# A change to a kernel

A Trainium2 kernel in Tile for eight cores. Each change is traced through the code before it is run; then its result is given, and at the end why.

## The inputs

From the reference program:

~~~python
D_MODEL = 1024
BATCH = 1
SEQ = 512
DEPTH = 2
N_MIXERS = 2
SSD_EXPAND = 2
D_INNER = SSD_EXPAND * D_MODEL
HEAD_DIM = 64
N_SSD_HEADS = D_INNER // HEAD_DIM
N_SSD_GROUPS = 4
HEADS_PER_GROUP = N_SSD_HEADS // N_SSD_GROUPS
D_STATE = 128
SSD_CONV = 4
CHUNK = 128
D_XBC = D_INNER + 2 * N_SSD_GROUPS * D_STATE
D_IN_PROJ = D_INNER + D_XBC + N_SSD_HEADS
DT_MIN = 1e-3
DT_MAX = 1e-1
A_MIN = 1.0
A_MAX = 16.0
POOL_WINDOWS = (2, 4, 8, 16)
N_POOL_GROUPS = len(POOL_WINDOWS)
POOL_GROUP_DIM = D_MODEL // N_POOL_GROUPS
D_FF = 2816
FFN_CONV = 3
EPS = 1e-6
kernel_name = 'hybrid_ssd_pool_convffn_trunk'
~~~

The reference program's inputs, by name, type and shape, before any split over the cores:

~~~text
x: bfloat16 [1, 512, 1024]
ssd_w_in: bfloat16 [1, 1024, 5152]
ssd_conv_w: bfloat16 [1, 4, 3072]
ssd_conv_b: bfloat16 [1, 3072]
ssd_dt_bias: bfloat16 [1, 32]
ssd_a_log: bfloat16 [1, 32]
ssd_d: bfloat16 [1, 32]
ssd_norm_w: bfloat16 [1, 2048]
ssd_w_out: bfloat16 [1, 2048, 1024]
pool_w: bfloat16 [1, 4, 256, 256]
pool_scale: bfloat16 [1, 1024]
ffn_w_up: bfloat16 [2, 1024, 5632]
ffn_conv_w: bfloat16 [2, 3, 5632]
ffn_conv_b: bfloat16 [2, 5632]
ffn_w_down: bfloat16 [2, 2816, 1024]
norm_mix_pre: bfloat16 [2, 1024]
norm_mix_post: bfloat16 [2, 1024]
norm_ffn_pre: bfloat16 [2, 1024]
norm_ffn_post: bfloat16 [2, 1024]
~~~

## The kernel

This version passes the check below. Parts that the changes do not touch are left out, as marked.

~~~python
import ml_dtypes
import numpy as np
import concourse.bass as bass
from concourse import mybir
BF = mybir.dt.bfloat16
F32 = mybir.dt.float32
ACT = mybir.ActivationFunctionType
OP = mybir.AluOpType
NH = 2
SEQ, D = 512, 1024
TH = SEQ // NH
TC = TH // 8
NCH = TH // 128
EPS = 1e-6
FB = [(0, 128), (128, 128), (256, 96)]
WINDOWS = (2, 4, 8, 16)
NP = 2
NB = 8 // NP
def input_shard_spec():
    return {
        "ssd_w_out": (None, ("core_a", "core_b", "hbm"), None),
        "ffn_w_down": (None, ("core_a", "core_b", "hbm"), None),
    }
# ... lines 24 to 43 left out
def kernel(tc, ins, outs):
# ... lines 45 to 60 left out
    G = [list(range(8))]
    n_sems = 64
    with tc.sbuf_pool(name="cst", bufs=1) as cp, \
# ... lines 64 to 66 left out
        def mm_tile():
            return mmp.tile([128, 512], F32, name="mm", tag="mm")
        def ms_tile():
            return msp.tile([128, 512], F32, name="ms", tag="ms")
        spid = nc.sync.partition_id()
        gpid = nc.gpsimd.partition_id()
        cb = cp.tile([128, 3, 128], BF, name="cb")
        nc.scalar.dma_start(out=cb[:], in_=c_bf[:, :, :])
        idf = cp.tile([128, 128], F32, name="idf")
        ident, mstrict, mtri = cb[:, 0, :], cb[:, 1, :], cb[:, 2, :]
        nc.scalar.preload_act_table_set("natural_log_exp_and_others")
        TO = NH * TC
        xown = cp.tile([TO, D], BF, name="xown")
        for h in range(NH):
            nc.sync.dma_start(out=xown[TC * h:TC * (h + 1), :], in_=x[0, bass.ds(spid * TC + h * TH, TC), :])
        prow = cp.tile([72, 128], BF, name="prow")
        names = ["norm_mix_pre", "norm_mix_post", "norm_ffn_pre", "norm_ffn_post"]
        nc.scalar.dma_start(out=prow[0:16, :], in_=ins["norm_mix_pre"][:, :].rearrange("l (b p) -> (l b) p", p=128))
        win = cp.tile([128, 8, 772], BF, name="win")
        wi = ins["ssd_w_in"]
        hv = cp.tile([128, 12], BF, name="hv")
        crow = cp.tile([5, 512], BF, name="crow")
        cw, cbi = ins["ssd_conv_w"], ins["ssd_conv_b"]
        def load_in(c0, start, n):
            nc.sync.dma_start(out=win[:, :, c0:c0 + n],
                              in_=wi[0, :, bass.ds(start, n)].rearrange("(k p) c -> p k c", p=128))
        def load_hv(eng, pid, i, nm):
            eng.dma_start(out=hv[:, 4 * i:4 * i + 4], in_=ins[nm][0, bass.ds(pid * 4, 4)].partition_broadcast(128))
        segs = lambda pid: ((0, pid * 256, 256), (256, (pid // 2) * 128 + 2048, 128), (384, (pid // 2) * 128 + 2560, 128))
        apid = nc.scalar.partition_id()
        for c0, st, n in segs(gpid):
            nc.gpsimd.dma_start(out=crow[0:4, c0:c0 + n], in_=cw[0, :, bass.ds(st, n)])
        for c0, st, n in segs(apid):
# ... lines 100 to 109 left out
        nrow = cp.tile([1, 256], BF, name="nrow")
# ... lines 111 to 115 left out
        frow = cp.tile([16, 352], BF, name="frow")
# ... lines 117 to 122 left out
        wout = cp.tile([128, 2, D], BF, name="wout")
        nc.sync.dma_start(out=wout[:], in_=ins["ssd_w_out"][0].rearrange("(k p) c -> p k c", p=128))
        wup, wdn = [], []
        wpool = cp.tile([128, 8, 256], BF, name="wpool")
        bown = cp.tile([TC, NH, 4, TC], BF, name="bown")
        bhalo = cp.tile([128, NH, 4, TC], BF, name="bhalo")
        bprev = cp.tile([128, NH, 4, TC], BF, name="bprev") if NH > 1 else None
        for l in range(2):
            wu = cp.tile([128, 8, 704], BF, name=f"wup{l}")
# ... lines 132 to 136 left out
            wd = cp.tile([128, 3, D], BF, name=f"wdn{l}")
# ... lines 138 to 142 left out
            if l == 0:
                nc.sync.dma_start(out=wpool[:], in_=ins["pool_w"][0].rearrange("g (k p) d -> p (g k) d", p=128))
                nc.sync.dma_start(out=bown[:], in_=c_own[bass.ds(spid, 1)].rearrange("o h p g t -> p (o h) (g t)"))
                nc.sync.dma_start(out=bhalo[:], in_=c_halo[bass.ds(spid, 1)].rearrange("o h p g t -> p (o h) (g t)"))
                if NH > 1:
                    nc.sync.dma_start(out=bprev[:], in_=c_prev[bass.ds(spid, 1)].rearrange("o h p g t -> p (o h) (g t)"))
        onesb = cp.tile([128, 128], BF, name="onesb")
        nc.vector.memset(onesb[:], 1.0)
        mhalf = cp.tile([64, 4], F32, name="mhalf")
        nc.vector.memset(mhalf[:], -0.5)
        onesf = cp.tile([64, 128], F32, name="onesf")
        nc.vector.memset(onesf[:], 1.0)
        pcol = cp.tile([128, 72], F32, name="pcol")
        ccol = cp.tile([128, 4, 5], F32, name="ccol")
        fcol = cp.tile([128, 3, 16], F32, name="fcol")
        W = {"mix_pre": 0, "mix_post": 16, "ffn_pre": 32, "ffn_post": 48, "pool_scale": 64}
        def bcT(ap, n):
            return ap.unsqueeze(2).to_broadcast([ap.shape[0], ap.shape[1], n])
        def wc(nm, l=0):
            o = W[nm] + 8 * l
            return pcol[:, o:o + 8]
        ps = ms_tile()
        pb = ps[:].bitcast(BF)
        nc.tensor.transpose(pb[:, 0:16], prow[0:16, :], ident[0:16, 0:16])
        nc.vector.tensor_copy(pcol[:, 0:16], pb[:, 0:16])
        mixw = pcol[:, 0:8]
        junk = wk.tile([TO, D], BF, name="junk", tag="junk", bufs=1)
        ss = cp.tile([TO, 1], F32, name="ss")
        nc.scalar.activation(junk[:], xown[:], ACT.Square, accum_out=ss[:])
        rs = cp.tile([TO, 1], F32, name="rs")
        nc.scalar.activation(rs[:], ss[:], ACT.Ln, bias=EPS, scale=1.0 / D)
        nc.scalar.activation(rs[:], rs[:], ACT.Exp, scale=-0.5)
        xn = wk.tile([TO, D], BF, name="xn", tag="junk2", bufs=1)
        nc.vector.tensor_scalar(xn[:], xown[:], rs[:, 0:1], None, OP.mult)
        ps = mm_tile()
        pb = ps[:].bitcast(BF)[:, 0:8 * TO].rearrange("p (b t) -> p b t", b=8)
        for b in range(8):
            nc.tensor.transpose(pb[:, b, :], xn[:, 128 * b:128 * (b + 1)], ident[0:TO, 0:TO])
        hown = cp.tile([128, NH, 8, TC], BF, name="hown")
        for h in range(NH):
            nc.vector.tensor_tensor(hown[:, h], pb[:, :, TC * h:TC * h + TC], bcT(mixw, TC), OP.mult)
        ps = mm_tile()
        pb = ps[:].bitcast(BF)[:, 0:8 * TO].rearrange("p (b t) -> p b t", b=8)
        for b in range(8):
            nc.tensor.transpose(pb[:, b, :], xown[:, 128 * b:128 * (b + 1)], ident[0:TO, 0:TO])
        xo = []
        for h in range(NH):
            xx = cp.tile([128, 8, TC], F32, name=f"xo{h}")
            nc.scalar.activation(xx[:], pb[:, :, TC * h:TC * h + TC], ACT.Copy)
            xo.append(xx)
        cdiag = cp.tile([128, 4, 5, 128], BF, name="cdiag")
        dcol = cp.tile([128, 2], F32, name="dcol")
        ddiag = cp.tile([128, 2, 128], BF, name="ddiag")
        fdiag = cp.tile([128, 2, 2, 3, 128], BF, name="fdiag")
        pcomb = cp.tile([128, 8], F32, name="pcomb")
        PE_BLK = [(0, 2), (1, 2)]
        def prep_conv():
            ps = ms_tile()
            pb = ps[:].bitcast(BF)
            for b in range(4):
                nc.tensor.transpose(pb[:, 6 * b:6 * b + 5], crow[0:5, 128 * b:128 * b + 128], ident[0:5, 0:5])
            nc.vector.tensor_copy(ccol[:], pb[:, 0:24].rearrange("p (b j) -> p b j", b=4)[:, :, 0:5])
            for b in range(4):
                for j in range(5):
                    nc.vector.tensor_scalar(cdiag[:, b, j, :], ident, ccol[:, b, j:j + 1], 0.5, OP.mult, OP.mult)
            hd = hv[:, 8:12].rearrange("p (b e) -> p b e", e=2)
            nc.vector.tensor_copy(dcol[0:64, :], hd[0:64, :, 0])
            nc.vector.tensor_copy(dcol[64:128, :], hd[64:128, :, 1])
            for b in range(2):
                nc.vector.tensor_scalar(ddiag[:, b, :], ident, dcol[:, b:b + 1], None, OP.mult)
        def ftap(b, i, l, j, n):
            o = 6 * i + 3 * l + j
            return fcol[0:n, b, o:o + 1]
        def fbias(b, i, l, n):
            o = 12 + 2 * i + l
            return fcol[0:n, b, o:o + 1]
        def prep_rest():
            ps = ms_tile()
            pb = ps[:].bitcast(BF)
            nc.tensor.transpose(pb[:, 0:72], prow[0:72, :], ident[0:72, 0:72])
            nc.vector.tensor_copy(pcol[:, 16:72], pb[:, 16:72])
            ncol = wk.tile([128, 2], F32, name="ncol", tag="ncol")
            for k in range(2):
                nc.tensor.transpose(pb[:, 256 + 2 * k:257 + 2 * k], nrow[0:1, 128 * k:128 * k + 128], ident[0:1, 0:1])
                nc.vector.tensor_copy(ncol[:, k:k + 1], pb[:, 256 + 2 * k:257 + 2 * k])
            for b, (f0, fn) in enumerate(FB):
                nc.tensor.transpose(pb[0:fn, 128 + 16 * b:144 + 16 * b], frow[:, f0:f0 + fn], ident[0:16, 0:16])
                nc.vector.tensor_copy(fcol[0:fn, b, :], pb[0:fn, 128 + 16 * b:144 + 16 * b])
            for l in range(2):
                for q, (i, b) in enumerate(PE_BLK):
                    n = FB[b][1]
                    for j in range(3):
                        nc.vector.tensor_scalar(fdiag[0:n, l, q, j, 0:n], ident[0:n, 0:n], ftap(b, i, l, j, n), None, OP.mult)
            for k in range(2):
                nc.vector.tensor_scalar(wout[:, k, :], wout[:, k, :], ncol[:, k:k + 1], 0.5, OP.mult, OP.mult)
            nc.vector.tensor_tensor(pcomb[:], wc("pool_scale"), wc("mix_post", 1), OP.mult)
        rsv, agv = {}, {}
        shared = []
        for h in range(NH):
            for p in range(NP):
                rt = cp.tile([128, 8, NB, TC], BF, name=f"rs_{h}{p}")
                at = cp.tile([128, 8, NB, TC], BF, name=f"ag_{h}{p}")
                for st in ("in", "mix", "f0", "f1"):
                    rsv[st, h, p] = rt
                    agv[st, h, p] = at
                shared += [rt[:], at[:]]
        ssr, hrv, fin = [], [], []
        for h in range(NH):
            a = cp.tile([TC, 8, 1], F32, name=f"ssr{h}")
            b_ = cp.tile([128, D], BF, name=f"hr{h}")
            c = nc.dram_tensor(f"fin{h}", [8 * TC, D], BF)
# ... lines 254 to 257 left out
        with tc.collective(replica_groups=G, shared_outs=shared, sems=n_sems) as cc:
            si = [0]
            def nsem():
                si[0] += 1
                return cc.sems[si[0] - 1]
            def send(dst, src, **kw):
                s = nsem()
                n = cc.remote_dma_broadcast_einops(dst, src, remote_sem=s, **kw)
                return (s, n, dst)
            def wait(hd_):
                s, n, dst = hd_
                cc.wait_inc(s, n, acquire=[dst])
            def P(d):
                return ("pe", d)
            def L(d):
                return ("lat", d)
            def stat(sq):
                p1 = ms_tile()
                for b in range(8):
                    nc.tensor.matmul(p1[0:TC, 0:1], sq[:, b, :], onesb[:, 0:1], start=b == 0, stop=b == 7)
                sb = wk.tile([TC, 1], F32, name="st_s", tag="st_s")
                nc.vector.tensor_scalar(sb[:], p1[0:TC, 0:1], 1.0 / D, EPS, OP.mult, OP.add)
                r = wk.tile([TC, 1], BF, name="st_r", tag="st_r")
                nc.gpsimd.tensor_tensor(r[:], sb[:], mhalf[0:TC, 0:1], OP.pow)
                yield L(1.3)
                p2 = ms_tile()
                nc.tensor.matmul(p2[:, 0:TC], r[:, 0:1].to_broadcast([TC, 128]), ident[0:TC, 0:TC], start=True, stop=True)
                return p2[:, 0:TC].unsqueeze(1)
            def postnorm(h, S, w, sq_src=None, out_bf=None):
                sq = wk.tile([128, 8, TC], BF, name="sq", tag="sq", bufs=3)
                nc.scalar.activation(sq[:], S if sq_src is None else sq_src, ACT.Square)
                mw = wk.tile([128, 8, TC], F32, name="mw", tag="mw", bufs=4)
                nc.vector.tensor_tensor(mw[:], S, bcT(w, TC), OP.mult)
                yield L(0.5)
                r = yield from stat(sq)
                nc.vector.tensor_tensor(mw[:], mw[:], r.to_broadcast([128, 8, TC]), OP.mult)
                dst = xo[h] if out_bf is None else out_bf
                nc.vector.tensor_tensor(dst[:], xo[h][:], mw[:], OP.add)
            def prenorm(h, w, out, pieces):
                sq = wk.tile([128, 8, TC], BF, name="sq2", tag="sq", bufs=3)
                nc.scalar.activation(sq[:], xo[h][:], ACT.Square)
                xw = wk.tile([128, 8, TC], F32, name="xw", tag="mw", bufs=4)
                nc.vector.tensor_tensor(xw[:], xo[h][:], bcT(w, TC), OP.mult)
                yield L(1.2)
                r = yield from stat(sq)
                n = 8 // pieces
                for p in range(pieces):
                    S_ = slice(n * p, n * p + n)
                    nc.vector.tensor_tensor(out[:, S_], xw[:, S_], r.to_broadcast([128, n, TC]), OP.mult)
            def rs_piece(st, h, p, src):
                return send(rsv[st, h, p][:], src[:], rearrange="R p S f g -> S p R f g")
            def evac(b, dst, ps):
                sv = ps[:, 0:TH].rearrange("p (s t) -> p s t", s=8)
                if b % 2 == 0:
                    nc.scalar.activation(dst, sv, ACT.Copy)
                else:
                    nc.vector.tensor_copy(dst, sv)
            def rs_send(st, h, lhs, rhs, early):
                K = len(rhs)
                hs = []
                for p in range(NP):
                    src = wk.tile([128, 8, NB, TC], BF, name="rssrc", tag="rssrc", bufs=4)
                    pss = []
                    e = early if p == 0 else 0
                    if e:
                        for b in range(NB):
                            ps = mm_tile()
                            pss.append(ps)
                            for k in range(e):
                                nc.tensor.matmul(ps[:, 0:TH], lhs(k, NB * p + b), rhs[k], start=k == 0, stop=False)
                        yield P(0.131 * e * NB)
                    for b in range(NB):
                        ps = pss[b] if e else mm_tile()
                        for k in range(e, K):
                            nc.tensor.matmul(ps[:, 0:TH], lhs(k, NB * p + b), rhs[k], start=k == 0, stop=k == K - 1)
                        evac(b, src[:, :, b, :], ps)
                        yield P(0.131 * (K - e))
                    hs.append(rs_piece(st, h, p, src))
                return hs
            def rs_recv(st, h, hs, scale=None):
                yield L(1.6)
                acc = mm_tile()[:, 0:8 * TC].rearrange("p (b t) -> p b t", b=8)
                for p in range(NP):
                    rt = rsv[st, h, p]
                    wait(hs[p])
                    src = rt
                    if scale is not None:
                        src = wk.tile([128, 8, NB, TC], BF, name="rsc", tag="rsc")
                        nc.vector.tensor_tensor(src[:], rt[:], scale.unsqueeze(2).to_broadcast([128, 8, NB, TC]), OP.mult)
                        yield L(0.7)
                    for r in range(8):
                        nc.tensor.matmul(acc[:, NB * p:NB * (p + 1), :], ident, src[:, r], start=r == 0, stop=r == 7)
                    yield P(0.55)
                return acc
            def ag_send(st, h, hb):
                return [send(agv[st, h, p][:], hb[:, NB * p:NB * (p + 1), :], repeat="R p f g -> S p R f g")
                        for p in range(NP)]
            def ag_wait(st, h, hs):
                for p in range(NP):
                    wait(hs[p])
                return [agv[st, h, k // NB][:, :, k % NB, :] for k in range(8)]
            pre = {}
            carry = cp.tile([128, 256], F32, name="carry")
            carryb = cp.tile([128, 256], BF, name="carryb")
            def halo_init(tile_, prev_tile, n, hl):
                if prev_tile is None:
                    nc.vector.memset(tile_[0:n, 0:hl], 0.0)
                else:
                    nc.vector.tensor_copy(tile_[0:n, 0:hl], prev_tile[0:n, TH:TH + hl])
            dtx = cp.tile([128, 4, 4], F32, name="dtx")
            dta = cp.tile([128, 4, 4], F32, name="dta")
            dt = cp.tile([128, 4, 4], F32, name="dt")
            aexp = cp.tile([128, 4], F32, name="aexp")
            adt = cp.tile([128, 4, 4], BF, name="adt")
            def dtproj(h):
                n = NCH
                S_ = slice(h * n, (h + 1) * n)
                pt = ms_tile()
                for k in range(8):
                    nc.tensor.matmul(pt[0:4, 0:TH], win[:, k, 768:772], agv["in", h, k // NB][:, :, k % NB, :],
                                     start=k == 0, stop=k == 7)
                dtt = wk.tile([4, TH], F32, name="dtt", tag="dtt")
                nc.vector.tensor_copy(dtt[:], pt[0:4, 0:TH])
                ps = ms_tile()
                for t in range(n):
                    nc.tensor.transpose(ps[:, 4 * t:4 * t + 4], dtt[:, 128 * t:128 * t + 128], idf[0:4, 0:4])
                nc.vector.tensor_tensor(dtx[:, S_], ps[:, 0:4 * n].rearrange("p (c h) -> p c h", c=n),
                                        hv[:, 0:4].unsqueeze(1).to_broadcast([128, n, 4]), OP.add)
                nc.scalar.activation(dta[:, S_], dtx[:, S_], ACT.Abs)
                nc.scalar.activation(dta[:, S_], dta[:, S_], ACT.Exp, scale=-1.0)
                nc.scalar.activation(dta[:, S_], dta[:, S_], ACT.Ln, bias=1.0)
                nc.vector.scalar_tensor_tensor(dt[:, S_], dtx[:, S_], 0.0, dta[:, S_], OP.max, OP.add)
                nc.vector.scalar_tensor_tensor(adt[:, S_], dt[:, S_], -1.0, aexp[:].unsqueeze(1).to_broadcast([128, n, 4]),
                                               OP.mult, OP.mult)
            def inproj(h, rhs, hook=None):
                zs = wk.tile([128, 2, TH], BF, name="zs", tag="zs", bufs=NH)
                cv = wk.tile([128, 4, TH], BF, name="cv", tag="cv", bufs=NH)
                def conv(b):
                    pt = pre[b, h]
                    ps2 = mm_tile()
                    for j in range(4):
                        nc.tensor.matmul(ps2[:, 0:TH], cdiag[:, b, j, :], pt[:, j:j + TH], start=j == 0, stop=False)
                    nc.tensor.matmul(ps2[:, 0:TH], cdiag[:, b, 4, :], onesb[:, 0:1].to_broadcast([128, TH]), start=False, stop=True)
                    th = wk.tile([128, TH], BF, name="th", tag="th")
                    nc.scalar.activation(th[:], ps2[:, 0:TH], ACT.Tanh)
                    nc.vector.scalar_tensor_tensor(cv[:, b, :], th[:], 1.0, ps2[:, 0:TH], OP.add, OP.mult)
                for b in range(6):
                    ps = mm_tile()
                    c0 = 256 + 128 * b if b < 4 else 128 * (b - 4)
                    for k in range(8):
                        nc.tensor.matmul(ps[:, 0:TH], win[:, k, c0:c0 + 128], rhs[k], start=k == 0, stop=k == 7)
                    if b < 4:
                        pt = cp.tile([128, TH + 3], BF, name=f"pre{b}_{h}")
                        halo_init(pt, pre.get((b, h - 1)), 128, 3)
                        pre[b, h] = pt
                        nc.scalar.activation(pt[:, 3:3 + TH], ps[:, 0:TH], ACT.Copy)
                    else:
                        th = wk.tile([128, TH], BF, name="thz", tag="th")
                        nc.scalar.activation(th[:], ps[:, 0:TH], ACT.Tanh, scale=0.5)
                        nc.vector.scalar_tensor_tensor(zs[:, b - 4, :], th[:], 1.0, ps[:, 0:TH], OP.add, OP.mult)
                    yield P(1.05)
                    if b == 1 and hook is not None:
                        hook()
                    if 2 <= b < 5:
                        conv(b - 2)
                        yield P(0.65)
                    if b == 4:
                        conv(3)
                        yield P(0.65)
                return zs, cv
            def ssd(h, zs, cv):
                yg = wk.tile([128, 2, TH], BF, name="yg", tag="yg", bufs=NH)
                st = {}
                def s1(c):
                    gc = h * NCH + c
                    L_ = slice(128 * c, 128 * (c + 1))
                    bank = ms_tile()
                    tp = bank[:, 0:192].bitcast(BF)
                    q = bank[:, 256:512]
                    lm = wk.tile([128, 4, 128], BF, name="lm", tag="lm")
                    nc.vector.tensor_tensor(lm[:], mstrict.unsqueeze(1).to_broadcast([128, 4, 128]),
                                            adt[:, gc, :].unsqueeze(2).to_broadcast([128, 4, 128]), OP.mult)
                    for b in range(3):
                        nc.tensor.transpose(tp[:, 128 * b:128 * b + 128], cv[:, b, L_], ident)
                    nc.tensor.matmul(q[:, 0:128], cv[:, 2, L_], cv[:, 3, L_], start=True, stop=True)
                    nc.tensor.matmul(q[:, 128:132], mstrict, adt[:, gc, :], start=True, stop=True)
                    nc.tensor.matmul(q[:, 132:136], onesb[:], adt[:, gc, :], start=True, stop=True)
                    dps = mm_tile()
                    for j in range(4):
                        nc.tensor.matmul(dps[:, 128 * j:128 * j + 128], lm[:, j, :], mtri, start=True, stop=True)
                    sm = wk.tile([128, 8], F32, name="sm", tag="sm")
                    nc.scalar.activation(sm[:], q[:, 128:136], ACT.Exp)
                    le = wk.tile([128, 4, 128], BF, name="le", tag="le")
                    nc.scalar.activation(le[:].rearrange("p h l -> p (h l)"), dps[:], ACT.Exp)
                    xdt = wk.tile([128, 256], BF, name="xdt", tag="xdt")
                    dtb = dt[:, gc, :].unsqueeze(2).to_broadcast([128, 4, 64])
                    nc.vector.tensor_tensor(xdt[:].rearrange("p (h q) -> p h q", h=4),
                                            tp[:, 0:256].rearrange("p (h q) -> p h q", h=4), dtb, OP.mult)
                    cbm = wk.tile([128, 128], BF, name="cbm", tag="cbm")
                    nc.vector.tensor_tensor(cbm[:], q[:, 0:128], mtri, OP.mult)
                    bn = None
                    if gc < 3:
                        bn = wk.tile([128, 128], BF, name="bn", tag="bn")
                        nc.scalar.activation(bn[:], tp[:, 256:384], ACT.Copy)
                    st[c] = [sm, le, xdt, cbm, bn]
                def s2(c):
                    gc = h * NCH + c
                    L_ = slice(128 * c, 128 * (c + 1))
                    sm, le, xdt, cbm, bn = st[c]
                    cs = None
                    if gc > 0:
                        aps = mm_tile()
                        for j in range(4):
                            nc.tensor.matmul(aps[:, 128 * j:128 * j + 128],
                                             adt[:, gc, j:j + 1].to_broadcast([128, 128]), mtri, start=True, stop=True)
                        ea = wk.tile([128, 4, 128], BF, name="ea", tag="ea")
                        nc.scalar.activation(ea[:].rearrange("p h l -> p (h l)"), aps[:], ACT.Exp)
                    xe = None
                    if gc < 3:
                        xe = wk.tile([128, 256], BF, name="xe", tag="xe")
                        nc.vector.tensor_tensor(xe[:].rearrange("p (h q) -> p h q", h=4),
                                                xdt[:].rearrange("p (h q) -> p h q", h=4),
                                                sm[:, 0:4].unsqueeze(2).to_broadcast([128, 4, 64]), OP.mult)
                    M = wk.tile([128, 4, 128], BF, name="M", tag="M")
                    nc.vector.tensor_tensor(M[:], le[:], cbm[:].unsqueeze(1).to_broadcast([128, 4, 128]), OP.mult)
                    if gc > 0:
                        cs = wk.tile([128, 4, 128], BF, name="cs", tag="cs")
                        nc.vector.tensor_tensor(cs[:], ea[:], cv[:, 3, L_].unsqueeze(1).to_broadcast([128, 4, 128]), OP.mult)
                    st[c] += [M, cs, xe]
                def s3(c):
                    gc = h * NCH + c
                    L_ = slice(128 * c, 128 * (c + 1))
                    sm, le, xdt, cbm, bn, M, cs, xe = st[c]
                    first, last = gc == 0, gc == 3
                    yp = mm_tile()
                    for b in range(2):
                        o = yp[:, 256 * b:256 * b + 256]
                        nc.tensor.matmul(o, ddiag[:, b, :], cv[:, b, L_].unsqueeze(1).to_broadcast([128, 2, 128]),
                                         start=True, stop=False)
                        if not first:
                            nc.tensor.matmul(o, carryb[:, 128 * b:128 * b + 128], cs[:, 2 * b:2 * b + 2, :], start=False, stop=False)
                        nc.tensor.matmul(o, xdt[:, 128 * b:128 * b + 128], M[:, 2 * b:2 * b + 2, :], start=False, stop=True)
                    if not last:
                        stp = mm_tile()
                        nc.tensor.matmul(stp[:, 0:256], bn[:], xe[:], start=True, stop=True)
                        if first:
                            nc.vector.tensor_copy(carry[:], stp[:, 0:256])
                        else:
                            c3 = carry[:].rearrange("p (h q) -> p h q", h=4)
                            nc.vector.tensor_tensor(c3, c3, sm[:, 4:8].unsqueeze(2).to_broadcast([128, 4, 64]), OP.mult)
                            nc.vector.tensor_tensor(carry[:], carry[:], stp[:, 0:256], OP.add)
                        nc.scalar.activation(carryb[:], carry[:], ACT.Copy)
                    yv = yp[:].rearrange("p (b e l) -> p b e l", b=2, e=2)
                    for e in range(2):
                        P_ = slice(64 * e, 64 * e + 64)
                        nc.vector.tensor_tensor(yg[P_, :, L_], yv[P_, :, e, :], zs[P_, :, L_], OP.mult)
                    sq = wk.tile([128, 2, 128], BF, name="ysq", tag="ysq")
                    nc.scalar.activation(sq[:], yg[:, :, L_], ACT.Square)
                    st[c].append(sq)
                for c in range(NCH):
                    s1(c)
# ... lines 519 to 528 left out
                yield L(0.6)
                p1 = ms_tile()
                for s_ in range(8):
                    c, o = divmod(TC * s_, 128)
                    sq = st[c][-1]
                    for b in range(2):
                        nc.tensor.matmul(p1[0:TC, s_:s_ + 1], sq[:, b, o:o + TC], onesb[:, 0:1], start=b == 0, stop=b == 1)
                ssn = wk.tile([TC, 8], F32, name="ssn", tag="ssn")
                nc.vector.tensor_copy(ssn[:], p1[0:TC, 0:8])
# ... lines 538 to 540 left out
            def mix_scale(h, hss):
                wait(hss)
                s8 = ssr[h][:].rearrange("p s f -> p (s f)").rearrange("p (g e) -> p g e", e=2)
                s4 = wk.tile([TC, 4], F32, name="s4", tag="s4")
                nc.vector.tensor_tensor(s4[:], s8[:, :, 0], s8[:, :, 1], OP.add)
                nc.vector.tensor_scalar(s4[:], s4[:], 0.25 / 512, EPS, OP.mult, OP.add)
                r4 = wk.tile([TC, 4], F32, name="r4", tag="r4")
                nc.gpsimd.tensor_tensor(r4[:], s4[:], mhalf[0:TC, :], OP.pow)
                yield L(1.3)
                dg = wk.tile([TC, 4, TC], BF, name="dg4", tag="dg4")
                nc.vector.tensor_tensor(dg[:], ident[0:TC, 0:TC].unsqueeze(1).to_broadcast([TC, 4, TC]),
                                        r4[:].unsqueeze(2).to_broadcast([TC, 4, TC]), OP.mult)
                yield L(0.4)
                p2 = ms_tile()
                nc.tensor.matmul(p2[:, 0:4 * TC], onesb[0:TC, :], dg[:].rearrange("p g t -> p (g t)"), start=True, stop=True)
                rb = wk.tile([128, 4, 2, TC], BF, name="rb", tag="rb")
                nc.vector.tensor_copy(rb[:], p2[:, 0:4 * TC].rearrange("p (g t) -> p g t", g=4).unsqueeze(2).to_broadcast([128, 4, 2, TC]))
                return rb[:].rearrange("p g e t -> p (g e) t")
            fpre = {}
            def ffn_up(l, h, rhs):
                hid = wk.tile([128, 3, TH], BF, name="hid", tag="hid", bufs=NH)
                sgs = {}
                def mms(b, i, ps, k0, k1):
                    f0, n = FB[b]
                    for k in range(k0, k1):
                        nc.tensor.matmul(ps[0:n, 0:TH], wup[l][:, k, 352 * i + f0:352 * i + f0 + n], rhs[k],
                                         start=k == 0, stop=k == 7)
                def post(b, i, ps):
                    f0, n = FB[b]
                    pt = wk.tile([128, TH + 2], BF, name="fpre", tag=f"fpre{b}{i}", bufs=NH)
                    halo_init(pt, fpre.get((l, b, i, h - 1)), n, 2)
                    fpre[l, b, i, h] = pt
                    nc.scalar.activation(pt[0:n, 2:2 + TH], ps[0:n, 0:TH], ACT.Copy)
                    if (i, b) in PE_BLK:
                        return
                    v = wk.tile([128, TH], F32, name="vacc", tag="vacc")
                    nc.vector.tensor_scalar(v[0:n, :], pt[0:n, 0:TH], ftap(b, i, l, 0, n), fbias(b, i, l, n), OP.mult, OP.add)
                    nc.vector.scalar_tensor_tensor(v[0:n, :], pt[0:n, 1:1 + TH], ftap(b, i, l, 1, n), v[0:n, :], OP.mult, OP.add)
                    vb = wk.tile([128, TH], BF, name="vb", tag="vb", bufs=5)
                    nc.vector.scalar_tensor_tensor(vb[0:n, :], pt[0:n, 2:2 + TH], ftap(b, i, l, 2, n), v[0:n, :], OP.mult, OP.add)
                    sgs[b, i] = vb
                def gate(b):
                    n = FB[b][1]
                    sg = wk.tile([128, TH], BF, name="sg", tag="sg", bufs=4)
                    nc.scalar.activation(sg[0:n, :], sgs[b, 0][0:n, :], ACT.Silu)
                    sgs[b, 0] = sg
                def mul(b):
                    n = FB[b][1]
                    nc.vector.tensor_tensor(hid[0:n, b, :], sgs[b, 1][0:n, :], sgs[b, 0][0:n, :], OP.mult)
                def pconv(b, i):
                    n = FB[b][1]
                    pt = fpre[l, b, i, h]
                    q = PE_BLK.index((i, b))
                    ps2 = mm_tile()
                    for j in range(3):
                        nc.tensor.matmul(ps2[0:n, 0:TH], fdiag[0:n, l, q, j, 0:n], pt[0:n, j:j + TH], start=j == 0, stop=j == 2)
                    if i == 0:
                        sg = wk.tile([128, TH], BF, name="sg", tag="sg", bufs=4)
                        nc.scalar.activation(sg[0:n, :], ps2[0:n, 0:TH], ACT.Silu, bias=fbias(b, i, l, n))
                        sgs[b, 0] = sg
                    else:
                        nc.vector.scalar_tensor_tensor(hid[0:n, b, :], ps2[0:n, 0:TH], fbias(b, i, l, n), sgs[b, 0][0:n, :],
                                                       OP.add, OP.mult)
                g, v = mm_tile(), mm_tile()
                for p in range(NP):
                    mms(0, 0, g, NB * p, NB * p + NB)
# ... lines 607 to 611 left out
                for b in (1, 2):
                    for i in range(2):
                        ps = mm_tile()
                        mms(b, i, ps, 0, 8)
                        post(b, i, ps)
# ... lines 617 to 619 left out
                        elif b == 1:
                            pass
                        if b == 2 and i == 1:
                            pconv(2, 0)
                        yield P(1.05)
                return hid, lambda: pconv(2, 1)
            def ffn_down(l, h, hid, tail):
                lhs = lambda k, b: wdn[l][0:FB[k][1], k, 128 * b:128 * b + 128]
                rhs = [hid[0:FB[k][1], k, :] for k in range(3)]
                K = 3
                hs = []
                st = f"f{l}"
                for p in range(NP):
                    src = wk.tile([128, 8, NB, TC], BF, name="rssrc", tag="rssrc", bufs=4)
# ... lines 634 to 642 left out
                    for b in range(NB):
                        k0 = 2 if b in pss else 0
                        ps = pss[b] if b in pss else mm_tile()
                        for k in range(k0, K):
                            nc.tensor.matmul(ps[:, 0:TH], lhs(k, NB * p + b), rhs[k], start=k == 0, stop=k == K - 1)
                        evac(b, src[:, :, b, :], ps)
                        yield P(0.131 * (K - k0))
                    hs.append(rs_piece(st, h, p, src))
                return hs
            def pool_mix(h):
                u = wk.tile([128, 8, TC], BF, name="ub", tag="hb", bufs=4)
                yield from prenorm(h, wc("mix_pre", 1), u, 1)
                yield L(0.4)
                tp = ms_tile()[0:TC, :].bitcast(BF)
                for b in range(8):
                    nc.tensor.transpose(tp[:, 128 * b:128 * b + 128], u[:, b, :], ident)
                un = wk.tile([TC, D], BF, name="un", tag="un")
# ... lines 660 to 663 left out
                yield L(2.4)
                mx = mm_tile()[:, 0:8 * TC].rearrange("p (b t) -> p b t", b=8)
                for b in range(8):
                    C = slice(128 * b, 128 * b + 128)
                    nc.tensor.matmul(mx[:, b, :], un[:, C], bown[:, h, b // 2, :], start=True, stop=False)
                    if h > 0:
                        nc.tensor.matmul(mx[:, b, :], hrv[h - 1][:, C], bprev[:, h, b // 2, :], start=False, stop=False)
                    nc.tensor.matmul(mx[:, b, :], hrv[h][:, C], bhalo[:, h, b // 2, :], start=False, stop=True)
                mb = wk.tile([128, 8, TC], BF, name="mb", tag="mb")
                nc.scalar.activation(mb[:], mx, ACT.Copy)
                yield P(0.6)
                yield L(0.5)
                S = mm_tile()[:, 0:8 * TC].rearrange("p (b t) -> p b t", b=8)
# ... lines 677 to 681 left out
                ms = wk.tile([128, 8, TC], F32, name="msc", tag="msc", bufs=1)
                nc.vector.tensor_tensor(ms[:], S, bcT(wc("pool_scale"), TC), OP.mult)
                yield P(0.5)
                yield from postnorm(h, S, pcomb[:], sq_src=ms[:])
            def finish_half(h, S):
                xb = wk.tile([128, 8, TC], BF, name="xb", tag="hb", bufs=4)
                yield from postnorm(h, S, wc("ffn_post", 1), out_bf=xb)
                yield L(0.8)
                tp = ms_tile()[0:TC, :].bitcast(BF)
                for b in range(8):
                    nc.tensor.transpose(tp[:, 128 * b:128 * b + 128], xb[:, b, :], ident)
                on = wk.tile([TC, D], BF, name="on", tag="un")
                nc.vector.tensor_copy(on[:, 0:512], tp[:, 0:512])
                nc.scalar.activation(on[:, 512:1024], tp[:, 512:1024], ACT.Copy)
                hd_ = send(fin[h][:, :], on[:], repeat="R p f -> S (R p) f")
                wait(hd_)
                nc.sync.dma_start(out=out[0, h * TH:(h + 1) * TH, :], in_=fin[h][:, :])
            def stream(h, rhs):
                if h == 0:
                    def hook():
                        dtproj(1)
                        nc.scalar.preload_act_table_set("exp_and_others")
                    dtproj(0)
                    zs, cv = yield from inproj(0, rhs, hook)
                    prep_rest()
                else:
                    yield L(6.0)
                    zs, cv = yield from inproj(1, rhs)
                yg, hss = yield from ssd(h, zs, cv)
                hs = yield from rs_send("mix", h, lambda k, b: wout[:, k, 128 * b:128 * b + 128],
                                        [yg[:, 0, :], yg[:, 1, :]], 0)
                sc = yield from mix_scale(h, hss)
                S = yield from rs_recv("mix", h, hs, scale=sc)
                yield from postnorm(h, S, wc("mix_post", 0))
                for l in range(2):
                    hb = wk.tile([128, 8, TC], BF, name="hb", tag="hb", bufs=4)
                    yield from prenorm(h, wc("ffn_pre", l), hb, NP)
                    hs = ag_send(f"f{l}", h, hb)
                    rhs = ag_wait(f"f{l}", h, hs)
                    yield L(1.9)
                    hid, tail = yield from ffn_up(l, h, rhs)
                    hs = yield from ffn_down(l, h, hid, tail)
                    S = yield from rs_recv(f"f{l}", h, hs)
                    if l == 0:
                        yield from postnorm(h, S, wc("ffn_post", 0))
                        yield from pool_mix(h)
                    else:
                        yield from finish_half(h, S)
            E = mybir.EngineType
            with tc.manual_schedule(engines={E.PE, E.Activation, E.DVE, E.Pool}):
                hs = [ag_send("in", h, hown[:, h]) for h in range(NH)]
                nc.scalar.activation(aexp[:], hv[:, 4:8], ACT.Exp)
                prep_conv()
                rin = [ag_wait("in", h, hs[h]) for h in range(NH)]
                gens = [stream(h, rin[h]) for h in range(NH)]
                clock = [0.0] * NH
                pe = 0.0
                live = list(range(NH))
                while live:
                    h = min(live, key=lambda q: (clock[q], q))
                    try:
                        kind, d = next(gens[h])
                    except StopIteration:
                        live.remove(h)
                        continue
                    if kind == "pe":
                        pe = max(pe, clock[h]) + d
                        clock[h] = pe
                    else:
                        clock[h] += d
~~~

## The check

Each version is built for the chip and then run in the instruction-level simulator with its race detector on. The run must end, and the outputs must be finite and agree with the reference within bounds. A version can fail by a data race, a semaphore race, a deadlock, NaN or inf, wrong values, a read of memory that it has not written, or a refusal by the build. The simulator fills memory that was never written with NaN and refuses most reads of bytes that still belong to an earlier tile. Tile gives a tile its slot at its first write; tiles of one tag take their slots in the order in which the code first writes them, while other ready work may be reordered; a deadlock over slots is found when the kernel is built.

## Change 1, to the kernel above

~~~diff
--- before.py
+++ after.py
@@ -195,6 +195,7 @@
         ddiag = cp.tile([128, 2, 128], BF, name="ddiag")
         fdiag = cp.tile([128, 2, 2, 3, 128], BF, name="fdiag")
         pcomb = cp.tile([128, 8], F32, name="pcomb")
+        ncol_ = cp.tile([128, 2], F32, name="ncol")
         PE_BLK = [(0, 2), (1, 2)]
         def prep_conv():
             ps = ms_tile()
@@ -221,7 +222,7 @@
             pb = ps[:].bitcast(BF)
             nc.tensor.transpose(pb[:, 0:72], prow[0:72, :], ident[0:72, 0:72])
             nc.vector.tensor_copy(pcol[:, 16:72], pb[:, 16:72])
-            ncol = wk.tile([128, 2], F32, name="ncol", tag="ncol")
+            ncol = ncol_
             for k in range(2):
                 nc.tensor.transpose(pb[:, 256 + 2 * k:257 + 2 * k], nrow[0:1, 128 * k:128 * k + 128], ident[0:1, 0:1])
                 nc.vector.tensor_copy(ncol[:, k:k + 1], pb[:, 256 + 2 * k:257 + 2 * k])
@@ -233,9 +234,10 @@
                     n = FB[b][1]
                     for j in range(3):
                         nc.vector.tensor_scalar(fdiag[0:n, l, q, j, 0:n], ident[0:n, 0:n], ftap(b, i, l, j, n), None, OP.mult)
+            nc.vector.tensor_tensor(pcomb[:], wc("pool_scale"), wc("mix_post", 1), OP.mult)
+        def prep_wout():
             for k in range(2):
-                nc.vector.tensor_scalar(wout[:, k, :], wout[:, k, :], ncol[:, k:k + 1], 0.5, OP.mult, OP.mult)
-            nc.vector.tensor_tensor(pcomb[:], wc("pool_scale"), wc("mix_post", 1), OP.mult)
+                nc.vector.tensor_scalar(wout[:, k, :], wout[:, k, :], ncol_[:, k:k + 1], 0.5, OP.mult, OP.mult)
         rsv, agv = {}, {}
         shared = []
         for h in range(NH):
@@ -389,7 +391,7 @@
                 nc.vector.scalar_tensor_tensor(dt[:, S_], dtx[:, S_], 0.0, dta[:, S_], OP.max, OP.add)
                 nc.vector.scalar_tensor_tensor(adt[:, S_], dt[:, S_], -1.0, aexp[:].unsqueeze(1).to_broadcast([128, n, 4]),
                                                OP.mult, OP.mult)
-            def inproj(h, rhs, hook=None):
+            def inproj(h, rhs, hooks):
                 zs = wk.tile([128, 2, TH], BF, name="zs", tag="zs", bufs=NH)
                 cv = wk.tile([128, 4, TH], BF, name="cv", tag="cv", bufs=NH)
                 def conv(b):
@@ -416,8 +418,8 @@
                         nc.scalar.activation(th[:], ps[:, 0:TH], ACT.Tanh, scale=0.5)
                         nc.vector.scalar_tensor_tensor(zs[:, b - 4, :], th[:], 1.0, ps[:, 0:TH], OP.add, OP.mult)
                     yield P(1.05)
-                    if b == 1 and hook is not None:
-                        hook()
+                    if b in hooks:
+                        hooks[b]()
                     if 2 <= b < 5:
                         conv(b - 2)
                         yield P(0.65)
@@ -425,6 +427,30 @@
                         conv(3)
                         yield P(0.65)
                 return zs, cv
+            dec = {}
+            def decay(gc):
+                lm = wk.tile([128, 4, 128], BF, name="lm", tag="lm")
+                nc.vector.tensor_tensor(lm[:], mstrict.unsqueeze(1).to_broadcast([128, 4, 128]),
+                                        adt[:, gc, :].unsqueeze(2).to_broadcast([128, 4, 128]), OP.mult)
+                q = ms_tile()
+                nc.tensor.matmul(q[:, 0:4], mstrict, adt[:, gc, :], start=True, stop=True)
+                nc.tensor.matmul(q[:, 4:8], onesb[:], adt[:, gc, :], start=True, stop=True)
+                sm = wk.tile([128, 8], F32, name="sm", tag="sm", bufs=4)
+                nc.scalar.activation(sm[:], q[:, 0:8], ACT.Exp)
+                ea = None
+                if gc > 0:
+                    aps = mm_tile()
+                    for j in range(4):
+                        nc.tensor.matmul(aps[:, 128 * j:128 * j + 128],
+                                         adt[:, gc, j:j + 1].to_broadcast([128, 128]), mtri, start=True, stop=True)
+                    ea = wk.tile([128, 4, 128], BF, name="ea", tag="ea", bufs=3)
+                    nc.scalar.activation(ea[:].rearrange("p h l -> p (h l)"), aps[:], ACT.Exp)
+                dps = mm_tile()
+                for j in range(4):
+                    nc.tensor.matmul(dps[:, 128 * j:128 * j + 128], lm[:, j, :], mtri, start=True, stop=True)
+                le = wk.tile([128, 4, 128], BF, name="le", tag="le", bufs=4)
+                nc.scalar.activation(le[:].rearrange("p h l -> p (h l)"), dps[:], ACT.Exp)
+                dec[gc] = (sm, le, ea)
             def ssd(h, zs, cv):
                 yg = wk.tile([128, 2, TH], BF, name="yg", tag="yg", bufs=NH)
                 st = {}
@@ -434,21 +460,10 @@
                     bank = ms_tile()
                     tp = bank[:, 0:192].bitcast(BF)
                     q = bank[:, 256:512]
-                    lm = wk.tile([128, 4, 128], BF, name="lm", tag="lm")
-                    nc.vector.tensor_tensor(lm[:], mstrict.unsqueeze(1).to_broadcast([128, 4, 128]),
-                                            adt[:, gc, :].unsqueeze(2).to_broadcast([128, 4, 128]), OP.mult)
                     for b in range(3):
                         nc.tensor.transpose(tp[:, 128 * b:128 * b + 128], cv[:, b, L_], ident)
                     nc.tensor.matmul(q[:, 0:128], cv[:, 2, L_], cv[:, 3, L_], start=True, stop=True)
-                    nc.tensor.matmul(q[:, 128:132], mstrict, adt[:, gc, :], start=True, stop=True)
-                    nc.tensor.matmul(q[:, 132:136], onesb[:], adt[:, gc, :], start=True, stop=True)
-                    dps = mm_tile()
-                    for j in range(4):
-                        nc.tensor.matmul(dps[:, 128 * j:128 * j + 128], lm[:, j, :], mtri, start=True, stop=True)
-                    sm = wk.tile([128, 8], F32, name="sm", tag="sm")
-                    nc.scalar.activation(sm[:], q[:, 128:136], ACT.Exp)
-                    le = wk.tile([128, 4, 128], BF, name="le", tag="le")
-                    nc.scalar.activation(le[:].rearrange("p h l -> p (h l)"), dps[:], ACT.Exp)
+                    sm, le, ea = dec[gc]
                     xdt = wk.tile([128, 256], BF, name="xdt", tag="xdt")
                     dtb = dt[:, gc, :].unsqueeze(2).to_broadcast([128, 4, 64])
                     nc.vector.tensor_tensor(xdt[:].rearrange("p (h q) -> p h q", h=4),
@@ -459,19 +474,12 @@
                     if gc < 3:
                         bn = wk.tile([128, 128], BF, name="bn", tag="bn")
                         nc.scalar.activation(bn[:], tp[:, 256:384], ACT.Copy)
-                    st[c] = [sm, le, xdt, cbm, bn]
+                    st[c] = [sm, le, xdt, cbm, bn, ea]
                 def s2(c):
                     gc = h * NCH + c
                     L_ = slice(128 * c, 128 * (c + 1))
-                    sm, le, xdt, cbm, bn = st[c]
+                    sm, le, xdt, cbm, bn, ea = st[c]
                     cs = None
-                    if gc > 0:
-                        aps = mm_tile()
-                        for j in range(4):
-                            nc.tensor.matmul(aps[:, 128 * j:128 * j + 128],
-                                             adt[:, gc, j:j + 1].to_broadcast([128, 128]), mtri, start=True, stop=True)
-                        ea = wk.tile([128, 4, 128], BF, name="ea", tag="ea")
-                        nc.scalar.activation(ea[:].rearrange("p h l -> p (h l)"), aps[:], ACT.Exp)
                     xe = None
                     if gc < 3:
                         xe = wk.tile([128, 256], BF, name="xe", tag="xe")
@@ -487,7 +495,7 @@
                 def s3(c):
                     gc = h * NCH + c
                     L_ = slice(128 * c, 128 * (c + 1))
-                    sm, le, xdt, cbm, bn, M, cs, xe = st[c]
+                    sm, le, xdt, cbm, bn, ea, M, cs, xe = st[c]
                     first, last = gc == 0, gc == 3
                     yp = mm_tile()
                     for b in range(2):
@@ -698,15 +706,15 @@
                 nc.sync.dma_start(out=out[0, h * TH:(h + 1) * TH, :], in_=fin[h][:, :])
             def stream(h, rhs):
                 if h == 0:
-                    def hook():
+                    def h1():
                         dtproj(1)
                         nc.scalar.preload_act_table_set("exp_and_others")
+                        prep_rest()
                     dtproj(0)
-                    zs, cv = yield from inproj(0, rhs, hook)
-                    prep_rest()
+                    zs, cv = yield from inproj(0, rhs, {1: h1, 2: lambda: decay(0), 3: lambda: decay(1), 4: prep_wout})
                 else:
                     yield L(6.0)
-                    zs, cv = yield from inproj(1, rhs)
+                    zs, cv = yield from inproj(1, rhs, {1: lambda: decay(2), 3: lambda: decay(3)})
                 yg, hss = yield from ssd(h, zs, cv)
                 hs = yield from rs_send("mix", h, lambda k, b: wout[:, k, 128 * b:128 * b + 128],
                                         [yg[:, 0, :], yg[:, 1, :]], 0)
@@ -738,7 +746,8 @@
                 pe = 0.0
                 live = list(range(NH))
                 while live:
-                    h = min(live, key=lambda q: (clock[q], q))
+                    t = max(pe, min(clock[q] for q in live))
+                    h = min(q for q in live if clock[q] <= t)
                     try:
                         kind, d = next(gens[h])
                     except StopIteration:
~~~

### Trace

1. The diff in order.
   - `ncol_` is a new `cp` tile, `[128, 2]` F32, replacing the `wk` tile of tag `ncol`.
   - `prep_rest` keeps its transposes, `fcol`, `fdiag` and `pcomb`. The in-place scaling of `wout` moves to `prep_wout`.
   - `inproj` takes a dictionary of hooks by `b`.
   - `decay(gc)` gathers `lm`, `sm`, `ea` and `le`, with one `ms` bank and one or two `mm` banks. Tags `sm` and `le` get 4 slots, `ea` 3.
   - `s1` and `s2` lose that code and, with `s3`, carry `ea` in `st[c]`.
   - `stream` moves `prep_rest` into `h1` and adds hooks 2, 3 and 4 for stream 0, and 1 and 3 for stream 1.
   - The tracing loop picks the lowest stream with `clock[q] <= t`.

2. `ncol_`: who writes it before `prep_wout` reads it? `ncol = ncol_` and `nc.vector.tensor_copy(ncol[:, k:k + 1], ...)` write columns 0 and 1 in `prep_rest`, at hook 1. `prep_wout` runs at hook 4 of the same stream. Both are VectorE writes and reads that Tile tracks. The read is of written bytes.

3. `wout`: could the mix matmuls read it unscaled, or could it be scaled twice? `prep_wout` appears only as hook 4 of stream 0. `rs_send("mix", ...)` of stream 0 follows `inproj` and `ssd` in the code, so Tile sees write then read. Stream 1 would have to trace its mix before stream 0 reaches b=4; step 5 settles that.

4. `prep_rest` at b=1: its inputs `prow`, `nrow` and `frow` are loaded above, partly in left-out lines, and its old position traced them after those lines too. It holds one `ms` bank, with no yield inside. Outside `prep_rest`, `pcol[:, 16:72]`, `fcol`, `fdiag` and `pcomb` have their first printed readers after the mix. Nothing reads them early.

5. The tracing loop by hand.
   - Start: `pe = 0`, clocks 0 and 0, so t=0 and stream 0 runs `dtproj(0)` and b=0. After `P(1.05)`, `pe` and `clock[0]` are both 1.05.
   - t=1.05 and stream 0 qualifies again. It goes on: b=1 to 2.10, `h1`, b=2 to 3.15, `decay(0)`, conv to 3.80, b=3 to 4.85, `decay(1)`, conv to 5.50, b=4 to 6.55, `prep_wout`, two convs to 7.85, b=5 to 8.90.
   - Only a "lat" yield in `ssd`, `L(0.6)` at the latest, puts `clock[0]` above `pe`. Then stream 1 starts and takes `L(6.0)`, which is below `pe`, and so traces b=0 at once.

   Therefore `dtproj(1)`, all `pre[b, 0]` and `prep_wout` are traced before any stream 1 instruction. That closes the question of step 3 as well.

6. Does stream 1 later pass stream 0, so that `carry`, `fpre[..., h - 1]` or `hrv[0]` is read unwritten? Stream 0 has the whole of `inproj(0)` in hand when stream 1 begins. Whenever stream 0 is ready at t it is taken, so after a "lat" yield it is held back by about one stream 1 chunk, 1.05 at most in printed lines. Stream 1 must trace six blocks and four convs before its own `s3`, while stream 0 needs only the rest of `ssd`. Stream 1 has the same later work at lower priority. Small holdups could add up, but stream 1 pays for every stretch of stream 0 in the same way, so no overtaking appears.

7. `decay` and its data. `decay(0)` and `decay(1)` read `adt[:, 0]` and `adt[:, 1]`, written by `dtproj(0)` as slice 0:2. `decay(2)` and `decay(3)` read slice 2:4 from `dtproj(1)`. `aexp` is written before the streams. `dec[gc]` exists for each `s1`: 0 and 1 after hooks 2 and 3, and 2 and 3 after stream 1's hooks 1 and 3, with `ssd(1)` later.

8. Slots. `sm` and `le` have 4 tiles in 4 slots, so none is recycled while `s3` still reads it; `ea` has 3 tiles (gc 1, 2, 3) in 3 slots. `lm` keeps the pool's default count, which is in a left-out line; each `lm` is done with after its four `dps` matmuls in the same call. The banks `q`, `aps` and `dps` are each evacuated inside `decay` by an `Exp`, with no yield between, so even one slot per tag could pass through in program order.

9. PSUM in `decay`. Columns 0:4 and 4:8 of `q` are two one-matmul groups with `start=True`. The Trainium skill, on PSUM, says such a flag clears the bits of the bank, not its data; nothing accumulates here, so the first result stays. `aps` and `dps` have four disjoint 128-column ranges on the same terms. The output is 512 F32, one bank. In `s1`, `tp` (384 BF in words 0:192) and `q[:, 0:128]` (words 256:384) remain disjoint, and the removed columns 128:136 have no reader left. ScalarE reads PSUM and writes SBUF, which is legal.

10. Lists. `s1` stores `[sm, le, xdt, cbm, bn, ea]`, six names in `s2`. `st[c] += [M, cs, xe]` makes nine, and `s3` unpacks `sm, le, xdt, cbm, bn, ea, M, cs, xe` in that order. `st[c][-1]` is still `sq`. In `s2`, `ea` is read only under `gc > 0`, where `decay` set it.

11. Activation tables. `h1` switches to `exp_and_others` after `dtproj(1)`, the last `Ln`. The Trainium skill, on ScalarE table sets, lists exp and tanh in that set, and `decay` and the convs need just those. The first `conv` comes at b=2, after the switch.

12. Exchanges. The sends are as many as before, and `nsem` still gives each its own semaphore. `rsv` and `agv` are reused per `h`, and within one stream the chain of send and wait is unchanged. `dtproj(1)` reads `agv["in", 1]` on TensorE ahead of `inproj(1)`; the skill states that matmuls complete in program order, so the later mix send covers that read. Each wait still follows its own core's send in every core's trace.

13. Does the new interleave ask for more tiles than there are slots? `S` is read by `postnorm` before its first yield, and statistics banks are released before yields. `msc` (1 slot) and its `S` live across `yield P(0.5)`; after a PE yield of stream 0, `clock[0] == pe` and stream 0 resumes at once. For stream 1 holding it, stream 0 would have to be at the same place, which step 6 excludes. `g`, `v`, `vb` (5 slots) and the early banks of `ffn_down` can be held by a paused stream 1. Lines of `ffn_up`, `ffn_down` and `ssd`, and the `mm` count, are left out, so this stays unproven, without a printed line that exhausts a tag.

14. Weighing. No certain fault is found. The riskiest new access is the early use of `adt[:, 2]` by `decay(2)` in stream 1, closed by `dtproj(1)` in `h1`, which step 5 places ahead of all of stream 1. The residual risk is a slot deadlock from the new interleave. The forecast is a pass.

Verdict before the run: it passes the check (chance of passing: 79 in 100).

### Result

The version deadlocked.

~~~text
concourse.bass_interp.DeadlockException: Deadlock detected!
Tile fpre_1620 (needed by I-1621, InstTensorCopy from kernel.py::368) is waiting for a slot of tag 'fpre21' of pool 'wk' (bufs=2); all of that tag's slots are held by fpre_1051, fpre_1553.
If the tiles on a line above must be live at the same time, raise bufs= for their tag or give some of them another tag.
Core 0, ins I-1628, InstActivation from kernel.py::607 deadlocked waiting for instruction I-1622, InstActivation from kernel.py::581 to start in instruction I-1628
Core 0, ins I-1634, InstMatmult from kernel.py::604 deadlocked waiting for instruction I-1621, InstTensorCopy from kernel.py::368 to complete in instruction I-1634
Core 0, ins I-1634, InstMatmult from kernel.py::604 deadlocked waiting for instruction I-1622, InstActivation from kernel.py::581 to complete in instruction I-1634
Core 0, ins I-1635, InstMatmult from kernel.py::604 deadlocked waiting for instruction I-1621, InstTensorCopy from kernel.py::368 to complete in instruction I-1635
Core 0, ins I-1635, InstMatmult from kernel.py::604 deadlocked waiting for instruction I-1622, InstActivation from kernel.py::581 to complete in instruction I-1635
Core 0, ins I-1635, InstMatmult from kernel.py::604 deadlocked waiting for instruction I-1634, InstMatmult from kernel.py::604 to start in instruction I-1635
Core 0, ins I-1636, InstMatmult from kernel.py::604 deadlocked waiting for instruction I-1635, InstMatmult from kernel.py::604 to start in instruction I-1636
Core 0, ins I-1637, InstTensorScalarPtr from kernel.py::610 deadlocked waiting for instruction I-1636, InstMatmult from kernel.py::604 to complete in instruction I-1637
Core 0, ins I-1637, InstTensorScalarPtr from kernel.py::610 deadlocked waiting fo
~~~

## Trying a fix

`fpre_1620` lacks a slot of `fpre21`, whose 2 slots hold `fpre_1051` and `fpre_1553`. Its first write, I-1621, is the `tensor_copy` in `halo_init`, so it belongs to stream 1. Only one order fits: `fpre_1051` is layer 0, stream 0; `fpre_1553` is layer 1, stream 0; `fpre_1620` is layer 0, stream 1. I-1621 itself reads `fpre_1051`, and layer 1 of stream 1 will read `fpre_1553`, so neither slot can be freed first. The new choice `h = min(q for q in live if clock[q] <= t)` let stream 0 run a layer ahead; step 6 excluded only the opposite overtaking. All six `fpre` tags share the pattern. Each needs a third slot; four cover both layers in any order and keep the priority. The message is cut.

~~~diff
--- before.py
+++ after.py
@@ -576,5 +576,5 @@
                 def post(b, i, ps):
                     f0, n = FB[b]
-                    pt = wk.tile([128, TH + 2], BF, name="fpre", tag=f"fpre{b}{i}", bufs=NH)
+                    pt = wk.tile([128, TH + 2], BF, name="fpre", tag=f"fpre{b}{i}", bufs=2 * NH)
                     halo_init(pt, fpre.get((l, b, i, h - 1)), n, 2)
                     fpre[l, b, i, h] = pt
~~~

Each `fpre` tag has four tiles, two layers by two streams, so four slots end all recycling there. The cost is 12 more tiles of 516 bytes, about 6.3 KiB per partition with padding, which the printed tiles leave room for. The remaining risk is the same interleave on `vb`, `sg` or the `mm` banks, with both streams inside `ffn_up`. Stream 1 had nearly finished that stretch when it stopped, so a pass is likelier. Chance of passing: 80 in 100.

The patched version passed the check.

The run confirms that the tile slots were the fault and that the larger tags fit in SBUF; the patched version was not run on a chip. The patch cures it, keeps the stream priority and gives up only memory. "Each needs a third slot" is shown for `fpre21` alone; for the other five tags, no run tested the need. Another place to mend is the choice of `h` in the loop.

## Why change 1 failed

Two rules decide the case. By the check's text, tiles of one tag are first written in code order, and a slot is free only after the last use of its tile, which is what the message's "held by" reports. A half 0 tile is used last by half 1 of the same layer, through `halo_init(pt, fpre.get((l, b, i, h - 1)), n, 2)`. Before the change, the least-clock choice gave an order in which two slots sufficed.

On a chip. The build stops while the instructions are being ordered, so no program exists and nothing reaches a chip.

The trace in hindsight. Step 13 ended "without a printed line that exhausts a tag". The line was printed: `tag=f"fpre{b}{i}", bufs=NH`. The step listed `msc`, `g`, `v` and `vb` but not `fpre`, whose lifetime crosses streams.

Step 6 named `fpre[..., h - 1]` but asked only whether stream 1 could overtake stream 0. It never bounded stream 0's lead, although step 5 had shown stream 0 being picked whenever its clock is at most t. Its remark that stream 1 "pays for every stretch of stream 0 in the same way" argues for a growing lead.

Step 8 counted only the tags that `decay` uses. Writing out the order half 0 layer 0, half 0 layer 1, half 1 layer 0 against two slots would have shown the cycle. The exact lead depends partly on left-out yields, but no printed line limits it to less than a layer. The arithmetic in step 5 holds.

To carry over. When a change alters how two traced streams interleave, recount the slots of every tag whose tiles live across a switch of streams, above all those that one stream writes and the other reads later, with the leading stream as far ahead as the new rule allows.
